# A change to a kernel

A Trainium2 kernel in raw Bass. Each change is traced through the code before it is run; then its result is given, and at the end why.

## The inputs

From the reference program:

~~~python
D_MODEL = 1024
BATCH = 1
SEQ = 256
DEPTH = 2
HEAD_DIM = 64
N_HEADS_GDN = 6
N_HEADS_DSW = 6
N_HEADS_SB = 4
D_GDN = N_HEADS_GDN * HEAD_DIM
D_DSW = N_HEADS_DSW * HEAD_DIM
D_SB = N_HEADS_SB * HEAD_DIM
D_MIX = D_GDN + D_DSW + D_SB
CONV_WIDTH = 4
GDN_CHUNK = 64
DSW_CONFIGS = ((128, 1), (512, 4), (2048, 16))
SB_BLOCK = 128
D_FF = 2816
N_EXPERTS = 8
TOP_K = 2
MOE_D_FF = 3584
PLE_DIM = 256
N_DENSE = (DEPTH + 1) // 2
N_MOE = DEPTH // 2
RMS_EPS = 1e-6
IN_SPLITS = (D_GDN,) * 4 + (N_HEADS_GDN,) * 2 + (D_DSW,) * 3 + (D_SB,) * 3
D_IN = 4 * D_GDN + 2 * N_HEADS_GDN + 3 * D_DSW + 3 * D_SB
kernel_name = 'hybrid_gdn_dilated_stickbreaking_moe'
F32 = jnp.float32
_drawn_inputs = setup_inputs
def setup_inputs(seed: int = 0) -> dict:
    key = jax.random.key(seed)
    ks = jax.random.split(key, 24)
    def nrm(k, shape, scale):
        return scale * jax.random.normal(k, shape, F32)
    dt = jnp.exp(jax.random.uniform(ks[6], (DEPTH, N_HEADS_GDN), F32, math.log(1e-3), math.log(1e-1)))
    return {
        'x': nrm(ks[0], (BATCH, SEQ, D_MODEL), 1.0),
        'p': nrm(ks[1], (DEPTH, BATCH, SEQ, PLE_DIM), 1.0),
        'attn_norm_w': 1.0 + nrm(ks[2], (DEPTH, D_MODEL), 0.02),
        'w_in': nrm(ks[3], (DEPTH, D_MODEL, D_IN), D_MODEL ** -0.5),
        'conv_w': nrm(ks[4], (DEPTH, CONV_WIDTH, 3 * D_GDN), CONV_WIDTH ** -0.5),
        'a_log': jnp.log(jax.random.uniform(ks[5], (DEPTH, N_HEADS_GDN), F32, 1.0, 16.0)),
        'dt_bias': dt + jnp.log(-jnp.expm1(-dt)),
        'gdn_norm_w': 1.0 + nrm(ks[7], (DEPTH, HEAD_DIM), 0.02),
        'dsw_norm_w': 1.0 + nrm(ks[8], (DEPTH, HEAD_DIM), 0.02),
        'sb_norm_w': 1.0 + nrm(ks[9], (DEPTH, HEAD_DIM), 0.02),
        'w_out': nrm(ks[10], (DEPTH, D_MIX, D_MODEL), D_MIX ** -0.5),
        'ffn_norm_w': 1.0 + nrm(ks[11], (DEPTH, D_MODEL), 0.02),
        'ffn_w1': nrm(ks[12], (N_DENSE, D_MODEL, D_FF), D_MODEL ** -0.5),
        'ffn_w3': nrm(ks[13], (N_DENSE, D_MODEL, D_FF), D_MODEL ** -0.5),
        'ffn_w2': nrm(ks[14], (N_DENSE, D_FF, D_MODEL), D_FF ** -0.5),
        'router_w': nrm(ks[15], (N_MOE, D_MODEL, N_EXPERTS), D_MODEL ** -0.5),
        'moe_w1': nrm(ks[16], (N_MOE, N_EXPERTS, D_MODEL, MOE_D_FF), D_MODEL ** -0.5),
        'moe_w3': nrm(ks[17], (N_MOE, N_EXPERTS, D_MODEL, MOE_D_FF), D_MODEL ** -0.5),
        'moe_w2': nrm(ks[18], (N_MOE, N_EXPERTS, MOE_D_FF, D_MODEL), MOE_D_FF ** -0.5),
        'ple_proj': nrm(ks[19], (DEPTH, PLE_DIM, D_MODEL), PLE_DIM ** -0.5),
        'ple_norm_w': 1.0 + nrm(ks[20], (DEPTH, D_MODEL), 0.02),
        'ple_gate': nrm(ks[21], (DEPTH, D_MODEL, D_MODEL), D_MODEL ** -0.5),
        'final_norm_w': 1.0 + nrm(ks[22], (D_MODEL,), 0.02),
    }
def setup_inputs(seed=0):
    import zlib
    import numpy as np
    out = dict(_drawn_inputs(seed))
    spreads = {}
    factors = {'gdn_norm_w': 18.714,
     'dsw_norm_w': 8.245,
     'sb_norm_w': 9.881,
     'ple_norm_w': 200.0,
     'final_norm_w': 22.621,
     'ffn_norm_w': 4.719}
    for name, (base, spread) in spreads.items():
        noise = np.random.default_rng([zlib.crc32(name.encode()), seed]).standard_normal(out[name].shape)
        drawn = base * np.exp(spread * noise) if base else spread * noise
        out[name] = jnp.asarray(drawn.astype(out[name].dtype))
    for name, factor in factors.items():
        out[name] = (out[name] * factor).astype(out[name].dtype)
    return out
~~~

## The kernel

This version passes the check below. Parts that the changes do not touch are left out, as marked.

~~~python
import itertools
from contextlib import ExitStack
import numpy as np
import concourse.bass as bass
from concourse import mybir
ALU = mybir.AluOpType
ACT = mybir.ActivationFunctionType
F32 = mybir.dt.float32
F32R = mybir.dt.float32r
I32 = mybir.dt.int32
AX_X = mybir.AxisListType.X
P = 128
T, D = 256, 1024
NB = T // P
KC = D // P
DEPTH = 2
# ... lines 17 to 22 left out
NE, TOPK, MFF = 8, 2, 3584
# ... lines 24 to 30 left out
HALF = P // 2
# ... lines 32 to 45 left out
MORE = most_extra_items()
NI = NE + MORE
WHOLE0 = NS + MORE
STATIC, RUN, LAST = 1, 2, 3
ORDER = ("first", "s0", "both", "s2", "w1", "w2", "small", "last")
MEMBERS = {name: (name,) for name in ORDER} | {"both": ("ms", "mb")}
AFTER = {"first": "s0", "s0": "both", "both": "s2", "s2": "w1", "w1": "w2", "w2": "small", "small": "small"}
BEFORE = {"s0": "first", "both": "s0", "s2": "both", "w1": "s2", "w2": "w1", "small": "small", "last": "small"}
ROUND_OF = {member: name for name in ORDER for member in MEMBERS[name]}
ROWS = {"w1": WIDE, "w2": WIDE, "mb": P}
ITEM_OF = {"s0": 0, "ms": 1, "s2": 2, "w1": WHOLE0, "w2": WHOLE0 + 1, "mb": NI - 1}
# ... lines 57 to 62 stand in the diff
SLOT = 2048
FILLERS, MORE_FILLERS = 9, 8
GS, GW = 4, 384
# ... lines 66 to 68 left out
NLEV = 7
# ... lines 70 to 78 left out
        self.sem, self.k = sem, 0
# ... lines 80 to 85 left out
class Now:
    def __init__(self, phase, i=None):
        self.phase, self.i = phase, i
    def plus(self, count, per, kind, phase=None):
        phase = self.phase if phase is None else phase
        if phase in (RUN, LAST):
            return self.i * per[RUN][kind] + count
        return count
class Tiles:
    def __init__(self):
        self.at, self.filled, self.drained, self.last, self.phase = {}, 0, {"v": 0, "a": 0}, {}, 0
        self.start, self.per = {}, {}
    def counts(self):
        return dict(fill=self.filled, **self.drained)
    def add(self, key, bank, who):
        self.filled += 1
        for w in who:
            self.drained[w] += 1
        self.at[key] = dict(bank=bank, filled=self.filled, before=self.last.get(bank), phase=self.phase, wrapped=0,
                            drained={w: self.drained[w] for w in who})
        self.last[bank] = self.at[key]
# ... lines 107 to 118 left out
                tile["before"], tile["wrapped"] = self.last[tile["bank"]], 1
        at = {k: start[k] + times * n for k, n in self.per[self.phase].items()}
        self.filled = at.pop("fill")
        self.drained = at
    def count(self, kind, tile, now, back=0):
        n = tile["filled"] if kind == "fill" else tile["drained"][kind]
# ... lines 125 to 136 left out
def turn_tiles(t, occ, banks):
    for c, bank in banks:
        t.add(("T", occ, c), bank, "av")
EARLY, LATE = (0, 1), (2, 3)
# ... lines 141 to 149 left out
    def add(key, who):
        t.add(key, n[0] % 8, who)
        n[0] += 1
# ... lines 153 to 198 left out
    for key, who in (("OT", 0), ("OT", 1), ("W0", "v"), ("S", "a"), ("KS0", "v"), ("KS1", "v"), ("U", "a"), ("QS0", "a"),
                     ("QS1", "a"), ("W1", "v"), ("O0", "a"), ("O1", "v"), ("OT", 4), ("OT", 2), ("OT", 3)):
# ... lines 201 to 235 left out
def whole_now(ph):
    return rows_now(ph) > HALF
# ... lines 238 to 242 left out
def buffer_of(ph, j):
    member = member_of(ph)
    name = ROUND_OF[member]
    return MEMBERS[name].index(member) if len(MEMBERS[name]) > 1 else j % 2
def place_of(ph):
    member = member_of(ph)
    return MEMBERS[ROUND_OF[member]].index(member)
def next_members(name):
    return list(enumerate(MEMBERS[AFTER[name]])) if name in AFTER else []
def first_gather_tiles(t):
    for half in range(2):
        t.add(("GA", "first", half), 2 + half, "a")
def gathered_whole_first(name):
    return sorted(next_members(name), key=lambda n: -rows_of_item(n[1]))
def gather_tiles(t, name):
    for i, member in gathered_whole_first(name):
        for half in range(2 if whole_now(member) else 1):
# ... lines 260 to 277 stand in the diff
        for ph in members:
            t.add(("A", ph, j), 0, "a")
            if j == WEIGHED:
                t.add(("GT", ph), 7, "a")
            t.add(("TT", ph, j - 1), 6, "v")
# ... lines 283 to 288 stand in the diff
        t.add(("TT", ph, NJ - 1), 6, "v")
        for m in range(2 if whole_now(ph) else 1):
            t.add(("YY", ph, m), result_bank(ph, m), "av" if ph == "last" else "a")
    for i, _ in next_members(name):
        if i:
            t.add(("A", begun(name, i), 0), 0, "a")
        t.add(("B", begun(name, i), 0), 1, "v")
    if name != "last":
        for ph in members:
# ... lines 298 to 324 left out
    round_tiles(t, "small")
    t.close_loop(0)
    t.begin(LAST)
    round_tiles(t, "last")
    last_ple_tiles(t)
    return (t,)
def plan_loads(tiles):
    order, until, turn = [], {}, {}
    early = [0]
    def add(key, tile, signal=False, behind=None):
        order.append(key)
        if signal:
            early[0] += 1
            until[key] = ("signal", early[0])
        else:
            until[key] = ("tile", tile)
        turn[key] = tiles.at[behind or tile]["filled"]
# ... lines 342 to 362 left out
    def group(ph, j, kinds="AB"):
# ... lines 364 to 368 left out
        for half in range(2):
# ... lines 370 to 378 left out
        for ph in MEMBERS[name]:
# ... lines 380 to 383 left out
    turns, rounds = list(order), {}
    for name in ORDER[1:]:
        start = early[0]
        at = len(order)
        rest_of_round(name)
        rounds[name] = order[at:]
        if name == "small":
# ... lines 391 to 399 stand in the diff
def expert_place(key):
    kind, _, j, half = key
    return 4 * NJ + 2 * j + half if kind == "C" else 4 * j + 2 * (kind == "B") + half
# ... lines 403 to 427 left out
    put("slots", np.tile(i, (P, 1)))
# ... lines 429 to 446 left out
COL_NORM = lambda occ: occ * KC
# ... lines 448 to 452 left out
NROW = 2 * DEPTH * HG + DEPTH * 3 * HD
def build(nc, x, stream, experts, columns, rows, final_w, consts, out):
    tiles = plan_tiles()[0]
    plan = plan_loads(tiles)
    n_before, per_load = len(plan["turns"]), len(plan["rounds"]["small"])
# ... lines 458 to 469 stand in the diff
    kept_free = [n for n, key in enumerate(plan["turns"]) if key[0] == "SCRATCH"]
# ... lines 471 to 491 stand in the diff
            return ctx.enter_context(nc.sbuf_tensor(name, shape, dt))
        def sem(name):
            return ctx.enter_context(nc.semaphore(name))
        ps = ctx.enter_context(nc.psum_tensor("ps", [P, 8, 512], F32))
        with nc.sbuf_tensor("raw", [P, RING, SLOT], F32) as raw:
            pass
        wlo = sb("wlo", [P, RING, SLOT], F32R)
        with nc.sbuf_tensor("upper", [P, RING, SLOT], F32) as upper:
# ... lines 500 to 505 left out
        hn = sb("hn", [P, NB, D])
        with nc.sbuf_tensor("attn", [P, 2 * KC * T], F32) as attn:
# ... lines 508 to 510 left out
        with nc.sbuf_tensor("scores", [P, 4 * T + 384], F32) as scores:
# ... lines 512 to 528 left out
        def area(name, start=0, width=None):
            a, w = place[name]
            return work[:, a + start:a + start + (w - start if width is None else width)]
# ... lines 532 to 534 left out
        def col(n):
            return cols[:, n:n + 1]
        ident, ones = cc("ident"), cc("ones")
# ... lines 538 to 547 left out
        coupling, small_t, small, outer = (area("xc", 256 * i, 256) for i in range(4))
# ... lines 549 to 574 left out
        def part(start, width):
            return work[:, start:start + width]
# ... lines 577 to 580 left out
        ms = [part(512 * i, 512) for i in range(2)]
        mg = [part(1024 + 512 * i, 512) for i in range(2)]
        beside = SPARE + 2 * SLOT
        pick, pickg = ([part(at, 256).rearrange("p (b s) -> p b s", b=NB) for at in ats]
                       for ats in ((4096, beside + D), (4352, beside + D + 256)))
# ... lines 586 to 591 stand in the diff
        def some(width):
            taken[0] += width
            return part(taken[0] - width, width)
# ... lines 595 to 614 left out
        x_small = attn[:, 0:KC * HALF].rearrange("p (k s) -> p k s", s=HALF)
        x_rows_of = {HALF: x_small} | {n: attn[:, at:at + KC * n].rearrange("p (k s) -> p k s", s=n) for n, at in ((WIDE, 512), (P, 2560))}
        turned_gated = [attn[:, 1536 + 512 * i:2048 + 512 * i] for i in range(2)]
        finw = cc("levels", 0, D)
# ... lines 619 to 624 stand in the diff
        s_hi, s_lo = sem("weights_upper_part_ready"), sem("weights_split")
        s_free = {"v": sem("psum_drained_by_vector"), "a": sem("psum_drained_by_scalar")}
        s_out = sem("output_written")
        s_vstep, s_astep, s_pstep = sem("vector_step"), sem("scalar_step"), sem("gpsimd_step")
        s_sumsq, s_rstd = sem("row_squares_summed"), sem("row_rstd_ready")
# ... lines 630 to 662 left out
        def bank(key, start=0, width=512):
            return ps[:, tiles.at[key]["bank"], start:start + width]
        def through(count, now, kind, phase=None):
            return count if now is None else now.plus(count, per, kind, phase)
        def filled(eng, key, now=None, back=0):
            tile = tiles.at[key]
            eng.wait_ge(s_fill, through(tiles.count("fill", tile, now, back), now, "fill", tile["phase"]))
        def drained(eng, key, who, now=None, back=0):
            tile = tiles.at[key]
            eng.wait_ge(s_free[who], through(tiles.count(who, tile, now, back), now, who, tile["phase"]))
        class Split:
# ... lines 674 to 683 left out
            def behind(self, key, most=RING):
                now = tiles.at[key]["filled"]
# ... lines 686 to 690 left out
                        self.one_more()
        def landed_slot(n):
            n = slot_of(n)
# ... lines 694 to 705 stand in the diff
        def landed(eng, n, it=None):
            eng.wait_ge(s_land[slot_of(n)], through(16 * loads_of_slot(n), it, "land"))
        def split_upper(n, it=None):
            landed(nc.scalar, n, it)
            nc.scalar.copy(upper_slot(n), landed_slot(n)).then_inc(s_hi, 1)
        def split_lower(n, it=None):
            nc.vector.wait_ge(s_hi, splits_through(n))
            nc.vector.tensor_tensor(lower_slot(n), landed_slot(n), upper_slot(n).bitcast(F32),
                                    ALU.subtract).then_inc(s_lo, 1)
        def ready(eng, key):
            eng.wait_ge(s_lo, splits_through(load_at[key]))
        def upper_ready(eng, key):
            eng.wait_ge(s_hi, splits_through(load_at[key]))
        def weights(key, start, width):
            n = load_at[key]
            return upper_slot(n)[:, start:start + width], lower_slot(n)[:, start:start + width]
# ... lines 722 to 739 left out
        def _(sp):
# ... lines 741 to 744 left out
            def load(src, order, n, now=None):
                for before in in_slot_before(n):
                    kind, what = plan["until"][order[before]]
                    if kind == "tile":
                        filled(sp, what, now)
                    else:
                        sp.wait_ge(s_used, through(what, now, "used"))
                sp.dma_start(landed_slot(n), src).then_inc(s_land[slot_of(n)], 16)
            def expert_slot(e, key):
                if e is None:
                    return experts[expert_place(key)]
                return experts[bass.ds(e * per_load + expert_place(key), 1), :, :].rearrange("a p f -> (a p) f")
# ... lines 757 to 763 left out
            def inverses_out_and_in(L):
# ... lines 765 to 768 left out
                sp.wait_ge(s_sinv, 2 * L + 2)
                sp.dma_start(diagonal_blocks(xt_rows), square(small_t)).then_inc(s_sout[1], 16)
                for i, (to, source) in enumerate(((xi, x_inv_rows), (xt, xt_rows))):
                    sp.wait_ge(s_sout[i], 16 * L + 16)
                    sp.dma_start(to.rearrange("p (s i) -> p s i", i=P), rows_of_systems(source)).then_inc(s_xin[i], 16)
            for n in range(n_stream):
# ... lines 775 to 778 left out
                if n == 2:
                    sp.dma_start(cst[:, P:NCONST], consts[:, P:NCONST]).then_inc(s_cst, 16)
# ... lines 781 to 784 left out
            for n in range(n_stream, n_before + ITEM_RING):
                if slot_of(n) >= 2 * RING and n < n_stream + ITEM_RING:
                    sp.wait_ge(s_hn, NB)
                load(expert_slot(None, static[n]), static, n)
            expert = {"s0": None}
            for n in range(n_before + ITEM_RING, n_run + ITEM_RING):
                key = static[n] if n < n_run else plan["rounds"]["small"][n - n_run]
                member = member_of(key[1])
# ... lines 793 to 798 stand in the diff
            with sp.Fori(0, rounds) as r:
                here, following = expert_of(r + LOOPED), expert_of(r + (LOOPED + 1))
                for k in range(ITEM_RING, per_load + ITEM_RING):
# ... lines 802 to 811 stand in the diff
                for m, signal in enumerate((s_resa, s_resv)):
                    sp.wait_ge(signal, b + 1)
                    sp.dma_start(out[P * b:P * b + P, 512 * m:512 * m + 512],
                                 res[:, b, 512 * m:512 * m + 512]).then_inc(s_out, 16)
            sp.wait_ge(s_out, 16 * 2 * NB)
        @block.gpsimd
        def _(pool):
            st = Count(s_pstep)
            def rstd(occ):
                pool.wait_ge(s_sumsq, 2 * NB * (occ + 1))
                nc.gpsimd.tensor_tensor(area("rs", 68, 2), area("rs", 64, 2), area("rs", 66, 2),
                                        ALU.add).then_inc(st.sem, st.up())
                pool.wait_ge(st.sem, st.n)
                nc.gpsimd.tensor_scalar(area("rs", 70, 2), area("rs", 68, 2), 1.0 / D, EPS, ALU.mult,
                                        ALU.add).then_inc(st.sem, st.up())
                pool.wait_ge(st.sem, st.n)
                nc.gpsimd.tensor_tensor(area("rstd", 0, 2), area("rs", 70, 2), area("rs", 32, 2), ALU.pow).then_inc(s_rstd, 1)
# ... lines 829 to 835 left out
                nc.gpsimd.tensor_tensor(area("rs", start, width), area("ss", 32 + start, width), area("rs", 32, width),
                                        ALU.pow).then_inc(s_ors, 1)
# ... lines 838 to 906 left out
                nc.gpsimd.tensor_tensor(area("rs", column, 1), area("rs", 32, 1), area("rs", 33, 1), ALU.add)
# ... lines 908 to 914 left out
            nc.gpsimd.memset(area("rs", 32, 32), -0.5).then_inc(st.sem, st.up())
# ... lines 916 to 933 left out
        def residual_ready(eng, occ, b, m, items):
            if occ == 0:
                eng.wait_ge(s_in, 16)
            elif occ in (1, 4):
                drained(eng, ("WO", occ // 3, b, m), "v")
            elif occ == 2:
                drained(eng, ("Y2", b, m), "v")
            elif occ == 5:
                drained(eng, ("SC", "last", b, m), "v", items)
            else:
                eng.wait_ge(s_ple, 4 * (occ // 3) - 3 + 2 * m + b)
        @block.scalar
        def _(act):
# ... lines 947 to 950 left out
            def squares_of(occ, m, items=None):
                for b in range(NB):
                    residual_ready(act, occ, b, m, items)
                    nc.scalar.activation(hn[:, b, 512 * m:512 * m + 512], h[:, b, 512 * m:512 * m + 512], ACT.Square,
                                         accum_out=area("rs", 64 + 2 * m + b, 1)).then_inc(s_sumsq, 1)
            def turned_residual(occ, which, items=None):
                if occ == 0:
                    act.wait_ge(s_small, 48)
                for c in which:
                    key = ("T", occ, c)
                    filled(act, key, items)
                    for k in (2 * c, 2 * c + 1):
                        ins = nc.scalar.activation(xh[:, T * k:T * k + T], bank(key, T * (k % 2), T), ACT.Copy,
                                                   scale=col(COL_NORM(occ) + k))
                    ins.then_inc(s_free["a"], 1)
# ... lines 966 to 985 left out
            def mixers(L):
# ... lines 987 to 1116 left out
                for parity in range(2):
                    key = (f"QS{parity}", L)
                    filled(act, key)
                    for k in range(parity, HG, 2):
                        ins = nc.scalar.activation(qs[:, k * HD:k * HD + HD], bank(key, k // 2 * HD, HD), ACT.Copy,
                                                   scale=area("eg", k, 1))
# ... lines 1123 to 1141 left out
            def ple(L, items=None):
# ... lines 1143 to 1149 left out
                for m in range(2):
                    for b in range(NB):
# ... lines 1152 to 1155 left out
                        nc.scalar.activation(sig[b], bank(key), ACT.Sigmoid,
                                             scale=area("rstd", b, 1)).then_inc(s_free["a"], 1)
# ... lines 1158 to 1197 left out
            def scatter_matrix(ph, now):
                filled(act, ("GT", ph), now)
                nc.scalar.copy(back[place_of(ph)], bank(("GT", ph), 0, T)).then_inc(s_free["a"], 1)
# ... lines 1201 to 1204 left out
            def small_results(ph, now):
                filled(act, ("YY", ph, 0), now)
                nc.scalar.copy(ysb[place_of(ph)][:, 0:512], bank(("YY", ph, 0))).then_inc(s_free["a"], 1)
            def whole_results(ph, now):
                y = ysb[place_of(ph)]
                for m in range(2):
                    key = ("YY", ph, m)
                    filled(act, key, now)
                    if rows_now(ph) == P:
                        nc.scalar.copy(y[:, 512 * m:512 * m + 512], bank(key)).then_inc(s_free["a"], 1)
                        continue
                    nc.scalar.copy(y[0:WIDE, 512 * m:512 * m + 384], bank(key, 0, 384)[0:WIDE])
                    for g in range(3):
# ... lines 1218 to 1223 stand in the diff
                    for ph in MEMBERS[name]:
                        before = j - apart
                        if before > 0:
                            drained(act, ("B", ph, before), "v", now)
                        elif before == 0:
                            drained(act, ("B", own(ph, 0), 0), "v", now, 1 if name == "small" else 0)
# ... lines 1230 to 1238 stand in the diff
                    drained(act, ("B", ph, NJ - 1), "v", now)
                silu(begun(name, 0), 0, now)
                for ph in MEMBERS[name]:
                    if whole_now(ph):
# ... lines 1243 to 1252 left out
            act.wait_ge(s_tab, 1)
            rounds = act.value_load(table[0:1, NI:NI + 1], min_val=1, max_val=1 + MORE)
            with act.Fori(0, rounds) as r:
# ... lines 1256 to 1269 stand in the diff
                filled(act, ("PG", 1, b, m), items)
                if n > 1:
                    act.wait_ge(s_ple, 4 + n - 1)
                nc.scalar.activation(sig[m], bank(("PG", 1, b, m)), ACT.Sigmoid,
                                     scale=area("rstd", b, 1)).then_inc(s_free["a"], 1)
# ... lines 1275 to 1277 left out
                nc.scalar.activation(hn[:, b, 512 * m:512 * m + 512], h[:, b, 512 * m:512 * m + 512], ACT.Square,
                                     accum_out=area("rs", 64 + 2 * m + b, 1)).then_inc(s_sumsq, 1)
# ... lines 1280 to 1283 left out
            def result(b):
                act.wait_ge(s_pre, b + 1)
                act.wait_ge(s_lasts, b + 1)
                nc.scalar.activation(res[:, b, 0:512], res[:, b, 0:512], ACT.Copy, scale=area("nm", b, 1)).then_inc(s_resa, 1)
# ... lines 1288 to 1295 left out
        def _(dve):
# ... lines 1297 to 1305 left out
            def turned_residual(occ, which, items=None):
                for c in which:
                    key = ("T", occ, c)
                    drained(dve, key, "a", items)
                    for k in (2 * c, 2 * c + 1):
                        ins = nc.vector.scalar_tensor_tensor(out=xl[:, T * k:T * k + T], in0=bank(key, T * (k % 2), T),
                                                             scalar=col(COL_NORM(occ) + k),
                                                             in1=xh[:, T * k:T * k + T].bitcast(F32), op0=ALU.mult,
                                                             op1=ALU.subtract)
                    ins.then_inc(s_free["v"], 1)
# ... lines 1316 to 1322 left out
            def gates(L):
# ... lines 1324 to 1461 left out
                        nc.vector.tensor_tensor(es(L, k), es(L, k), cc("earlier"), ALU.mult).then_inc(s_sps, 1)
# ... lines 1463 to 1470 left out
                    nc.vector.scalar_tensor_tensor(out=zs(k), in0=zs(k), scalar=1.0, in1=cc("earlier"),
                                                   op0=ALU.min, op1=ALU.mult).then_inc(s_aT, 1)
# ... lines 1473 to 1556 left out
                    ins = nc.vector.tensor_tensor(vb, vb, per_head(area("rs", start + b * count, count), count), ALU.mult)
# ... lines 1558 to 1680 left out
                    ins = nc.vector.tensor_scalar(pick[0][:, b, 0:HALF], cc("slots", 0, HALF), 1.0, pos_first[:, b:b + 1], ALU.add,
                                                  ALU.is_equal)
# ... lines 1683 to 1685 left out
                    ins = nc.vector.tensor_scalar(pickg[i][:, b, :], cc("slots" if rows > HALF else "places"), of[:, 0, b:b + 1], of[:, 0, NB + b:NB + b + 1],
                                                  ALU.is_equal, ALU.mult)
# ... lines 1688 to 1694 left out
                        ins = nc.vector.tensor_scalar(pick[i][:, b, 0:rows], cc("slots", 0, rows), now_place[i][:, 0, b:b + 1], None,
                                                      ALU.is_equal)
# ... lines 1697 to 1859 left out
            def rest_of_round(name, now=None):
                members = MEMBERS[name]
                for j in range(1, NJ):
# ... lines 1863 to 1867 left out
                    if name == "s0" and j == 2:
                        places_in_items()
                        weights_of_rows(0, item_table, HALF).then_inc(s_weigh, 1)
# ... lines 1871 to 1874 left out
                if name != "last":
                    for i, _ in next_members(name):
                        product(begun(name, i), 0, now)
                    for ph in members:
                        for b in range(NB):
                            for m in range(2):
                                add_to_residual(("SC", ph, b, m), b, m, now)
# ... lines 1882 to 1897 stand in the diff
            rounds = dve.value_load(table[0:1, NI:NI + 1], min_val=1, max_val=1 + MORE)
            with dve.Fori(0, rounds) as r:
                rest_of_round("small", Now(RUN, r))
            items = Now(LAST, rounds)
            rest_of_round("last", items)
            def gated(b, m):
                n = 2 * b + m
                drained(dve, ("PG", 1, b, m), "a", items)
# ... lines 1906 to 1911 left out
            def last_rstd(b):
                dve.wait_ge(s_sumsq, 2 * NB * 6 + 2 * b + 2)
                nc.vector.tensor_tensor(area("rs", 68 + b, 1), area("rs", 64 + b, 1), area("rs", 66 + b, 1),
                                        ALU.add).then_inc(s_total, 1)
            def result(b):
                dve.wait_ge(s_root, b + 1)
                nc.vector.reciprocal(area("nm", b, 1), area("rs", 70 + b, 1)).then_inc(s_lasts, 1)
# ... lines 1919 to 1931 left out
        def _(pe):
            def opened(key, now=None):
                tile = tiles.at[key]
                before = tile["before"]
                if before is None:
                    return
                for who in before["drained"]:
                    pe.wait_ge(s_free[who], through(tiles.count(who, before, now, tile["wrapped"]), now, who, before["phase"]))
# ... lines 1940 to 1947 left out
            def turned_residual(occ, which, items=None):
                residual_ready(pe, occ, NB - 1, which[0] // 2, items)
                for c in which:
                    opened(("T", occ, c), items)
                    for q in range(4):
                        k, b = 2 * c + q // 2, q % 2
                        ins = pe.transpose(bank(("T", occ, c), P * q, P), h[:, b, P * k:P * k + P], ident)
                    ins.then_inc(s_fill, 1)
# ... lines 1956 to 1961 left out
            def chunk_ready(turned, k, items=None):
                if turned is not None and k % 2 == 0:
                    drained(pe, turned + (k // 2,), "v", items)
# ... lines 1965 to 1969 left out
            def upper_products(out, x, w, start):
                (xu, xd), (wu, _) = x, w
                pe.matmul(out, xu, wu, start=start, stop=False)
                return pe.matmul(out, xd, wu, start=False, stop=False)
            def lower_product(out, x, w, stop):
                return pe.matmul(out, x[0], w[1], start=False, stop=stop)
            def x_part(start, width):
                return xh[:, start:start + width], xl[:, start:start + width]
# ... lines 1978 to 2203 left out
                         lambda k: ps[lanes(k), tiles.at[("S", L)]["bank"], HD * (k // 2):HD * (k // 2) + HD])
# ... lines 2205 to 2411 left out
            def down(ph, j, now):
# ... lines 2413 to 2417 left out
                for half in range(2):
                    name = ("C", ph, j, half)
                    landed(pe, load_at[name], now)
                    for q in range(2):
                        c = 2 * half + q
                        start, stop = j == 0 and c == 0, j == NJ - 1 and c == 3
                        if rows_now(ph) == P:
                            for m in range(2):
                                ins = full_products(("YY", ph, m), rows[:, P * c:P * c + P],
                                                    unsplit(name, D * q + 512 * m, 512), start, stop)
                                if stop:
                                    ins.then_inc(s_fill, 1)
                        elif whole:
# ... lines 2431 to 2433 left out
                            for m in range(2):
                                ins = wide_products(("YY", ph, m), group_rows, unsplit(name, D * q + 512 * m, 512), start, stop)
                                if stop:
                                    ins.then_inc(s_fill, 1)
                        else:
                            at = P * (c % 2) + HALF * (c // 2)
                            ins = small_products(("YY", ph, 0), rows[:, at:at + HALF], unsplit(name, D * q, D), 512, start, stop)
                            if stop:
                                ins.then_inc(s_fill, 1)
                    if j < NJ - 1 or half == 0:
                        ins.then_inc(s_used, 1)
            def scattered(ph, now):
                rows, y, of_rows = rows_now(ph), ysb[place_of(ph)], back[place_of(ph)]
                drained(pe, ("GT", ph), "a", now)
                for who in ("av" if ph == "last" else "a"):
                    drained(pe, ("YY", ph, 1 if whole_now(ph) else 0), who, now)
                for b in range(NB):
                    for m in range(2):
                        opened(("SC", ph, b, m), now)
                        here = slice(0, rows) if whole_now(ph) else slice(HALF * m, HALF * m + HALF)
# ... lines 2454 to 2486 stand in the diff
                    for ph in members:
                        up("A", ph, j, now)
                        if j == WEIGHED:
                            scatter_matrix(ph, now)
                        drained(pe, ("B", own(ph, j - 1), j - 1), "v", now, 1 if name == "small" and j == 1 else 0)
                        gathers = j == NJ - 1 and ph == members[-1] and name != "last"
                        if gathers:
                            gather_ready(name, now)
                        turn(ph, j - 1, now)
                        if gathers:
# ... lines 2497 to 2502 stand in the diff
                for ph in members:
                    drained(pe, ("B", ph, NJ - 1), "v", now)
                    turn(ph, NJ - 1, now)
                    down(ph, NJ - 1, now)
                for i, member in following:
                    if i:
                        drained(pe, ("GA", begun(name, i), 1 if whole_now(member) else 0), "a", now)
# ... lines 2510 to 2517 left out
            drained(pe, ("GA", "first", 1), "a")
# ... lines 2519 to 2528 left out
            rounds = pe.value_load(table[0:1, NI:NI + 1], min_val=1, max_val=1 + MORE)
# ... lines 2530 to 2537 left out
def slot(*parts):
# ... lines 2539 to 2544 left out
def kernel(**inputs):
# ... lines 2546 to 2548 left out
    plan = plan_loads(plan_tiles()[0])
    per_load = len(plan["each"])
# ... lines 2551 to 2555 left out
    def load(key):
        kind = key[0]
        if kind == "J":
            L, g, half = key[1:]
            lo, hi = ((z0, dq0), (dv0, sq0), (sv0, sv0 + DS))[g]
            return slot(k_major(w_in[L][:, lo:hi])[:, 4 * half:4 * half + 4])
        if kind == "I":
            L, c = key[1:]
            every = np.concatenate([w_in[L][:, q0:z0], w_in[L][:, dq0:dv0], w_in[L][:, sq0:sv0]], 1)
            return slot(chunks_of(every[:, 2 * P * c:2 * P * c + 2 * P]))
        if kind in ("WO", "PG"):
            L, m, half = key[1:]
            w = k_major(a["w_out" if kind == "WO" else "ple_gate"][L][:, 512 * m:512 * m + 512])
            if kind == "WO":
                w = w[:, list(OUT_CHUNKS)]
            return slot(w[:, 4 * half:4 * half + 4])
        if kind == "w13":
            at = slice(P * key[1], P * key[1] + P)
            return slot(chunks_of(a["ffn_w1"][0][:, at]), chunks_of(a["ffn_w3"][0][:, at]))
        if kind == "w2":
            return slot(k_major(a["ffn_w2"][0][2 * P * key[1]:2 * P * key[1] + 2 * P]))
        if kind == "PP":
            return slot(k_major(a["ple_proj"][key[1]]))
        return slot(k_major(np.ascontiguousarray(a["p"][key[1], 0].T)))
    stream = np.stack([load(key) for key in plan["before"][:-FIRST] + plan["after"][plan["last"]:]])
    experts = np.empty((NE, per_load, P, SLOT), np.float32)
    for key in plan["each"]:
        n, (kind, _, j, half) = expert_place(key), key
# ... lines 2584 to 2609 left out
~~~

## The check

Each version is built for the chip and then run in the instruction-level simulator with its race detector on. The run must end, and the outputs must be finite and agree with the reference within bounds. A version can fail by a data race, a semaphore race, a deadlock, NaN or inf, wrong values, a read of memory that it has not written, or a refusal by the build. The simulator fills memory that was never written with NaN and refuses most reads of bytes that still belong to an earlier tile.

## Change 1, to the kernel above

~~~diff
--- before.py
+++ after.py
@@ -57,6 +57,8 @@
 LOOPED = 3
 FIRST = 4
 WEIGHED, CHOSEN = 3, 4
+TURNED = 1
+GATE_STEPS = {2: 0, 3: 1, 4: 2, 5: 3}
 RING, LEAD = 6, 4
 ITEM_RING = 14
 SPARE = 9280
@@ -260,18 +262,18 @@
             alone = len(MEMBERS[AFTER[name]]) == 1
             t.add(("GA", begun(name, i), half), (7, 3)[half] if alone or whole_now(member) else 2, "a")
 def scatter_tiles(t, ph):
-    banks = (2, 7, 6, 3) if ph == "last" else (3, 7, 3, 7) if ROUND_OF[ph] == "both" else (2, 3, 2, 3) if whole_now(ph) else (2, 3, 5, 7)
+    banks = (1, 6, 4, 1) if ph == "last" else (3, 7, 3, 7) if ROUND_OF[ph] == "both" else (2, 3, 2, 3) if whole_now(ph) else (2, 3, 5, 7)
     for n, (b, m) in enumerate(itertools.product(range(NB), range(2))):
         t.add(("SC", ph, b, m), banks[n], "v")
 def result_bank(ph, m):
     return (5, 2)[m] if ph == "mb" else 4 + m
 def last_ple_tiles(t):
+    t.add(("YT",), 0, "a")
     scatter_tiles(t, "last")
-    turn_tiles(t, 5, [(c, c) for c in EARLY])
-    turn_tiles(t, 5, [(2, 7), (3, 3)])
+    t.add(("Q",), 0, "av")
     for b in range(NB):
         for m in range(2):
-            t.add(("PG", 1, b, m), ((4, 5), (2, 6))[m][b], "a")
+            t.add(("PG", 1, b, m), ((2, 5), (3, 7))[b][m], "a")
 def round_tiles(t, name):
     members = MEMBERS[name]
     for j in range(1, NJ):
@@ -283,6 +285,9 @@
             if j == NJ - 1 and ph == members[-1]:
                 gather_tiles(t, name)
             t.add(("B", ph, j), 1, "v")
+            if name == "last" and j == TURNED:
+                for c, bank in enumerate((2, 3, 5, 7)):
+                    t.add(("T", 5, c), bank, "a")
     for i, _ in next_members(name)[:1]:
         t.add(("A", begun(name, i), 0), 0, "a")
     for ph in members:
@@ -391,9 +396,9 @@
             per_signal = {RUN: early[0] - start}
             early[0] = start
     at = len(order)
-    for half in range(2):
-        for m in range(2):
-            add(("PG", 1, m, half), ("PG", 1, 1, m), behind=("PG", 1, half, m))
+    for m in range(2):
+        for half in range(2):
+            add(("PG", 1, m, half), ("PG", 1, 1, m))
     return dict(before=[key for key in turns if key[0] != "SCRATCH"], turns=turns, rounds=rounds, gates=order[at:],
                 each=rounds["small"], after=rounds["last"] + order[at:], last=len(rounds["last"]), until=until, turn=turn,
                 per_signal=per_signal)
@@ -458,12 +463,13 @@
     static = plan["turns"] + [key for name in ORDER[1:-2] for key in plan["rounds"][name]]
     n_run = len(static)
     through_run = static + plan["rounds"]["small"]
-    through_last = static + plan["rounds"]["last"]
-    n_end, n_gates = len(through_last), n_run + 2 * per_load
+    in_ring = plan["gates"][2:]
+    last = plan["rounds"]["last"][:ITEM_RING] + in_ring + plan["rounds"]["last"][ITEM_RING:]
+    n_last = n_run + NI * per_load
+    through_last = dict(enumerate(static)) | {n_last + i: key for i, key in enumerate(last)}
     load_at = {key: n for n, key in enumerate(static)}
-    load_at |= {key: n for n, key in enumerate(through_last) if n >= n_run}
+    load_at |= {key: n for n, key in through_last.items() if n >= n_last}
     load_at |= {key: n for n, key in enumerate(through_run) if n >= n_run}
-    load_at |= {key: n_gates + g for g, key in enumerate(plan["gates"])}
     assert per_load % ITEM_RING == 0
     laps = per_load // ITEM_RING
     n_stream = n_before - FIRST
@@ -471,21 +477,26 @@
     freed = [(n_stream + k) % RING for k in range(RING)]
     ring_of_items = [slot for k in freed[:4] for slot in (k, RING + k)] + [2 * RING, 2 * RING + 1]
     ring_of_items += [slot for k in freed[4:] for slot in (k, RING + k)]
+    free_slots = [ring_of_items[(n_run + k - n_stream) % ITEM_RING] for k in range(ITEM_RING)]
+    last_slots = []
+    for key in last:
+        last_slots.append(free_slots.pop(0))
+        if key not in in_ring:
+            free_slots.append(last_slots[-1])
     def slot_of(n):
         if n < n_stream:
             return n % RING
-        if n >= n_gates:
-            return freed[n - n_gates]
+        if n >= n_last:
+            return last_slots[n - n_last]
         return ring_of_items[(n - n_stream) % ITEM_RING]
     def loads_before(n):
-        return range(n) if n < n_gates else itertools.chain(range(n_end), range(n_gates, n))
+        return range(n) if n < n_last else itertools.chain(range(n_run), range(n_last, n))
     def last_load_before(slot, n):
         found = [m for m in loads_before(n) if (m % RING + RING == slot if m < n_stream and RING <= slot < 2 * RING else slot_of(m) == slot)]
         return found[-1] if found else None
     def in_slot_before(n):
-        slots = (slot_of(n), slot_of(n) + RING) if n >= n_gates else (slot_of(n),)
-        found = [m for m in (last_load_before(slot, n) for slot in slots) if m is not None]
-        return [max(found)] if found else []
+        found = last_load_before(slot_of(n), n)
+        return [] if found is None else [found]
     per = {RUN: dict(tiles.per[RUN], land=16 * laps, used=plan["per_signal"][RUN], items=1)}
     with ExitStack() as ctx:
         def sb(name, shape, dt=F32):
@@ -586,6 +597,9 @@
         back = [part(at, 256) for at in (4608, beside + D + 512)]
         logits = part(4608, 256)[0:NE]
         ysb = [part(at, D) for at in (4864, beside)]
+        h_turned = [attn[:, at:at + T] for at in (*range(2560, 4096, T), 512, 512 + T)]
+        y_turned, y_gated = attn[:, 0:512], attn[:, 1024:1536]
+        gate_slots = [part(beside, SLOT), hn.rearrange("p b c -> p (b c)")]
         def ple_part(b, m):
             return part(2048 + D * b + 512 * m, 512)
         taken = [5888]
@@ -619,6 +633,8 @@
         res = part(4096, NB * D).rearrange("p (b c) -> p b c", b=NB)
         s_in, s_small, s_cst = sem("x_landed"), sem("small_inputs_landed"), sem("constants_landed")
         s_fw = sem("final_weight_landed")
+        s_gate_in = [sem(f"gate_weights_landed_{g}") for g in range(2)]
+        s_gate = sem("gate_weights_scaled")
         s_land = [sem(f"weights_landed_{i}") for i in range(ITEM_RING)]
         s_fill = sem("psum_filled")
         s_used = sem("weights_used_within_a_tile")
@@ -694,12 +710,13 @@
             if n < 2 * RING:
                 return (raw if n < RING else upper)[:, n % RING, :]
             return part(SPARE + SLOT * (n - 2 * RING), SLOT)
+        def gate_slot(g):
+            return gate_slots[g] if g < 2 else landed_slot(load_at[plan["gates"][g]])
         def lower_slot(n):
             return wlo[:, slot_of(n), :]
         def upper_slot(n):
             return whi[:, slot_of(n), :]
         def splits_through(n):
-            n = n if n < n_stream else n_stream + n - n_gates
             return n + 1 - sum(m <= n for m in kept_free)
         def loads_of_slot(n):
             return 1 + sum(slot_of(m) == slot_of(n) and m not in kept_free for m in loads_before(n))
@@ -793,6 +810,9 @@
                 if len(expert) == 1 and member not in expert:
                     sp.wait_ge(s_tab, 1)
                 if member not in expert:
+                    if member == "w2":
+                        filled(sp, ("SC", "mb", 1, 1))
+                        sp.dma_start(gate_slot(0), stream[n_stream - DEPTH]).then_inc(s_gate_in[0], 16)
                     expert[member] = expert_of(LOOPED if member == "small" else ITEM_OF[member])
                 load(expert_slot(expert[member], key), through_run, n)
             rounds = sp.value_load(table[0:1, NI:NI + 1], min_val=1, max_val=1 + MORE)
@@ -802,10 +822,12 @@
                     key = plan["rounds"]["small"][k % per_load]
                     load(expert_slot(following if k >= per_load or "+" in key[1] else here, key), through_run, n_run + k, Now(RUN, r))
             last_expert = expert_of(rounds + LOOPED)
-            for n in range(n_run + ITEM_RING, n_end):
-                load(expert_slot(last_expert, through_last[n]), through_last, n, Now(LAST, rounds))
-            for g in range(len(plan["gates"])):
-                load(stream[n_stream - DEPTH + g], through_last, n_gates + g, Now(LAST, rounds))
+            filled(sp, ("GA", "small+0", 0), Now(LAST, rounds))
+            sp.dma_start(gate_slot(1), stream[n_stream - DEPTH + 1]).then_inc(s_gate_in[1], 16)
+            for n in range(n_last + ITEM_RING, n_last + len(last)):
+                key = through_last[n]
+                load(expert_slot(last_expert, key) if key[0] != "PG" else stream[n_stream - DEPTH + plan["gates"].index(key)],
+                     through_last, n, Now(LAST, rounds))
             filled(sp, ("WO", 1, 1, 1))
             sp.dma_start(finw, final_w).then_inc(s_fw, 16)
             for b in range(NB):
@@ -1218,6 +1240,15 @@
                         ins = nc.scalar.copy(y[GROUP * g:GROUP * g + GROUP, 512 * m + 384:512 * m + 512],
                                              bank(key, P * g, P)[WIDE:P])
                     ins.then_inc(s_free["a"], 1)
+            def scaled_gate(g, now):
+                if g < 2:
+                    act.wait_ge(s_gate_in[g], 16)
+                else:
+                    landed(act, load_at[plan["gates"][g]], now)
+                for q in range(4):
+                    w = gate_slot(g)[:, 512 * q:512 * q + 512]
+                    ins = nc.scalar.activation(w, w, ACT.Copy, scale=col(COL_NORM(5) + 4 * (g % 2) + q))
+                ins.then_inc(s_gate, 1)
             def rest_of_round(name, now=None):
                 apart = 3 - len(MEMBERS[name])
                 for j in range(1, NJ):
@@ -1230,9 +1261,21 @@
                         silu(ph, j, now)
                         if j == WEIGHED:
                             scatter_matrix(ph, now)
+                    if name == "last" and j == TURNED:
+                        for c in range(4):
+                            filled(act, ("T", 5, c), now)
+                            for k in (2 * c, 2 * c + 1):
+                                ins = nc.scalar.copy(h_turned[k], bank(("T", 5, c), T * (k % 2), T))
+                            ins.then_inc(s_free["a"], 1)
+                        scaled_gate(0, now)
+                    if name == "last" and j == 3:
+                        scaled_gate(1, now)
+                    if name == "last" and j == 4:
+                        scaled_gate(2, now)
+                        scaled_gate(3, now)
                 if name == "last":
                     filled(act, ("YY", "last", 0), now)
-                    nc.scalar.copy(ysb[0][0:HALF, 0:512], bank(("YY", "last", 0))[0:HALF]).then_inc(s_free["a"], 1)
+                    nc.scalar.copy(ysb[0][:, 0:T], bank(("YY", "last", 0), 0, T)).then_inc(s_free["a"], 1)
                     return
                 gathered(name, now)
                 for ph in MEMBERS[name]:
@@ -1256,14 +1299,16 @@
                 rest_of_round("small", Now(RUN, r))
             items = Now(LAST, rounds)
             rest_of_round("last", items)
-            for n in range(n_gates, n_gates + 2):
-                split_upper(n, items)
-            turned_residual(5, EARLY, items)
-            squares_of(5, 0, items)
-            squares_of(5, 1, items)
-            turned_residual(5, LATE, items)
-            for n in range(n_gates + 2, n_gates + 4):
-                split_upper(n, items)
+            filled(act, ("YT",), items)
+            nc.scalar.copy(y_turned, bank(("YT",))).then_inc(s_free["a"], 1)
+            for b in range(NB):
+                for m in range(2):
+                    residual_ready(act, 5, b, m, items)
+                    nc.scalar.activation(attn[:, 2560:3072], h[:, b, 512 * m:512 * m + 512], ACT.Square,
+                                         accum_out=area("rs", 64 + 2 * m + b, 1)).then_inc(s_sumsq, 1)
+            nc.scalar.activation(area("rs", 59, 1), area("rs", 33, 1), ACT.Sigmoid)
+            filled(act, ("Q",), items)
+            nc.scalar.copy(y_gated[:, 0:T], bank(("Q",), 0, T)).then_inc(s_free["a"], 1)
             act.wait_ge(s_rstd, 6)
             def gate_and_squares(b, m, between=None):
                 n = 2 * b + m
@@ -1882,16 +1927,12 @@
                     return
                 ph = "last"
                 filled(dve, ("YY", ph, 0), now)
-                nc.vector.tensor_copy(ysb[0][HALF:P, 0:512], bank(("YY", ph, 0))[HALF:P]).then_inc(s_free["v"], 1)
-                for n in range(n_gates, n_gates + 2):
-                    split_lower(n, now)
+                nc.vector.tensor_copy(ysb[0][:, T:512], bank(("YY", ph, 0), T, T)).then_inc(s_free["v"], 1)
                 for b in range(NB):
                     for m in range(2):
                         add_to_residual(("SC", ph, b, m), b, m, now)
-                for which in (EARLY, LATE):
-                    turned_residual(5, which, now)
-                for n in range(n_gates + 2, n_gates + 4):
-                    split_lower(n, now)
+                filled(dve, ("Q",), now)
+                nc.vector.tensor_copy(y_gated[:, T:512], bank(("Q",), T, T)).then_inc(s_free["v"], 1)
             for name in ORDER[1:-2]:
                 rest_of_round(name)
             dve.wait_ge(s_tab, 1)
@@ -2454,33 +2495,50 @@
                         at = 512 * m if whole_now(ph) else 0
                         pe.matmul(bank(("SC", ph, b, m)), of_rows[here, P * b:P * b + P], y[here, at:at + 512], start=True,
                                   stop=True).then_inc(s_fill, 1)
-            def last_ple(it):
-                scattered("last", it)
-                turned_residual(5, EARLY, it)
-                def gate_half(b, m, half):
-                    key, name = ("PG", 1, b, m), ("PG", 1, m, half)
+            def turned_rows(it):
+                drained(pe, ("SC", "small", 1, 1), "v", it)
+                for c in range(4):
+                    opened(("T", 5, c), it)
+                    for q in range(4):
+                        k, b = 2 * c + q // 2, q % 2
+                        ins = pe.transpose(bank(("T", 5, c), P * q, P), h[:, b, P * k:P * k + P], ident)
+                    ins.then_inc(s_fill, 1)
+            def gate_of_earlier(g, it):
+                m, half = g // 2, g % 2
+                if g == 0:
+                    drained(pe, ("T", 5, 3), "a", it)
+                pe.wait_ge(s_gate, g + 1)
+                for b in range(NB):
                     if half == 0:
-                        opened(key, it)
-                    upper_ready(pe, name)
+                        opened(("PG", 1, b, m), it)
                     for q in range(4):
                         k = 4 * half + q
-                        if (b, m) == (0, 0):
-                            chunk_ready(("T", 5), k, it)
-                        upper_products(bank(key), x_part(T * k + P * b, P), weights(name, 512 * q, 512), k == 0)
-                    ready(pe, name)
-                    for q in range(4):
-                        k = 4 * half + q
-                        ins = lower_product(bank(key), x_part(T * k + P * b, P), weights(name, 512 * q, 512), k == KC - 1)
-                    if half:
-                        ins.then_inc(s_fill, 1)
-                for m in range(2):
-                    for b in range(NB):
-                        gate_half(b, m, 0)
-                    if m == 0:
-                        turned_residual(5, LATE, it)
+                        pe.matmul(bank(("PG", 1, b, m)), h_turned[k][:, P * b:P * b + P], gate_slot(g)[:, 512 * q:512 * q + 512],
+                                  start=(k == 0), stop=False)
+            def last_ple(it):
+                for who in "av":
+                    drained(pe, ("YY", "last", 0), who, it)
+                opened(("YT",), it)
+                for q in range(4):
+                    ins = pe.transpose(bank(("YT",), P * q, P), ysb[0][:, P * q:P * q + P], ident)
+                ins.then_inc(s_fill, 1)
+                scattered("last", it)
+                drained(pe, ("YT",), "a", it)
+                opened(("Q",), it)
+                for k in range(KC):
+                    at = P * (k % 4) + HALF * (k // 4)
+                    for m in range(2):
+                        w = gate_slot(2 * m + k // 4)[:, 512 * (k % 4):512 * (k % 4) + 512]
+                        ins = pe.matmul(bank(("Q",))[HALF * m:HALF * m + HALF], y_turned[:, at:at + HALF], w, start=(k == 0),
+                                        stop=(k == KC - 1))
+                ins.then_inc(s_fill, 1)
+                for who in "av":
+                    drained(pe, ("Q",), who, it)
                 for b in range(NB):
                     for m in range(2):
-                        gate_half(b, m, 1)
+                        here = slice(HALF * m, HALF * m + HALF)
+                        pe.matmul(bank(("PG", 1, b, m)), back[0][here, P * b:P * b + P], y_gated[here], start=False,
+                                  stop=True).then_inc(s_fill, 1)
             def rest_of_round(name, now=None):
                 members, following = MEMBERS[name], next_members(name)
                 for j in range(1, NJ):
@@ -2497,6 +2555,10 @@
                             gather(name, now)
                         up("B", ph, j, now)
                         down(ph, j - 1, now)
+                        if name == "last" and j == TURNED:
+                            turned_rows(now)
+                        if name == "last" and j in GATE_STEPS:
+                            gate_of_earlier(GATE_STEPS[j], now)
                 for i, member in following[:1]:
                     drained(pe, ("GA", begun(name, i), 1 if whole_now(member) else 0), "a", now)
                     up("A", begun(name, i), 0, now)
~~~

### Trace

1. Hunks in order.
- `TURNED = 1`, `GATE_STEPS`: constants.
- Tile plan: SC "last" banks (1,6,4,1); new YT and Q in bank 0; PG banks b0:(2,3), b1:(5,7), read as `((2,5),(3,7))[b][m]`; T,5,c in banks 2,3,5,7 after B(last,1), drained by "a" only.
- plan_loads: gate order becomes (m0h0, m0h1, m1h0, m1h1).
- `in_ring`, `last`, `n_last`, `last_slots`, `slot_of`, `loads_before`, `in_slot_before`.
- New views `h_turned`, `y_turned`, `y_gated` in `attn`; `gate_slots` = `part(beside, SLOT)` and `hn`.
- Semaphores `s_gate_in[0..1]`, `s_gate`; `gate_slot`; `splits_through` simplified.
- SP: gate 0 DMA before "w2", gate 1 DMA after the loop, last loads rewritten.
- ACT: `scaled_gate`, T copies, YY column split, YT and Q copies, squares into `attn[:, 2560:3072]`, a Sigmoid into rs[59].
- DVE: YY column split, Q copy; splits and `turned_residual(5)` removed.
- PE: `turned_rows`, `gate_of_earlier`, new `last_ple`.

2. Banks, correcting step 1: `((2,5),(3,7))[b][m]` gives (0,0)→2, (0,1)→5, (1,0)→3, (1,1)→7. T,5,c sits in 2,3,5,7, so each PG's `before` is a T tile, unless a later tile takes the bank. The round plan has `if j == WEIGHED: t.add(("GT", ph), 7, "a")` for every member, "last" included. T,5,3 is added at j=1, GT at j=3, so PG(1,1,1) has `before` = GT("last") in bank 7. PE order: j=3 `scatter_matrix` fills GT, ACT drains it at j=3. PG(1,1,1) has m=1, opened at g=2, j=4, through `opened`, which waits for the GT drain. PG m=0 (banks 2, 3) opens at j=2. GT's own `before` is T,5,3, already drained by `drained(pe, ("T",5,3), "a")` at g=0. Bank 7 is used in sequence. SC "last" uses 1, 6, 4, 1, YY "last" uses 4, none of them 2/3/5/7; `gather_tiles("last")` adds nothing as "last" is not in AFTER.

3. Counter order. PE fills: B(1), then down(0) with no fill, then T×4: matches the plan. ACT drains: A(1), T×4, A(2): matches. Tail PE: YY, YT, SC×4, Q, PG×4. ACT: YY, YT, Q, PG. DVE: YY, SC×4, Q. All agree with `last_ple_tiles`.

4. Slots. `last` = 14 keys, 2 gates, the rest. `free_slots` starts with the slots that loads n_run..n_run+13 use, which are the ones the loop prefetched (per_load % 14 == 0). Indices 0..13 take f0..f13 and return them; index 14 and 15 (gates 2, 3) take f0, f1 for good; the rest cycles over f2..f13. `loads_before(n)` chains range(n_run) and range(n_last, n), so `loads_of_slot(n_last+i)` equals `loads_of_slot(n_run+i)` for i<14; `Now(LAST, rounds)` adds rounds·16·laps. The prefetched load in the last trip is number base+rounds·laps+1 in its slot: consistent. Gate 2 waits on the `until` of key last[0], gate 3 on last[1].

5. Does `load_at` collide? The order is last keys (n ≥ n_last), then small keys; the keys carry the phase name. The first 14 keys of "last" include any ("A","last",1..) loads, while group 0 belongs to "small+0". Lines that fix the order are left out.

6. Deadlock? Gate 2 is issued once last[0] is consumed, early in the round; ACT waits for it at j=4. SP's `filled(sp, ("GA","small+0",0), Now(LAST, rounds))`: the tile has phase RUN, so `plus` gives rounds·per + count, where count comes from `tiles.count` (lines 125–136 left out). If count is the first-trip value n, the wait is rounds·per+n, the fill one trip beyond the final one (trip rounds−1 gives (rounds−1)·per+n). The passing loop uses `back=1` for `name == "small" and j == 1` and `back=0` for "last" on the same "small+0" tile, in `drained(pe, ("B", own(ph, j-1), j-1), "v", now, ...)`. That usage means back=0 under LAST names the final trip's instance, and back=1 under RUN the previous trip's. The constant agrees with count adjusting for LAST; the new waits follow that convention, as does `drained(pe, ("SC","small",1,1), "v", it)`.

7. Gate 1 DMA into `hn`. It waits for the GA fill of the final small trip, the last gather (reader of normalised rows if `hn` holds them; gather lines left out). Half 0 is the only half for a small item. Earlier ACT writes to `hn` are long past through the chain. Later: `gate_and_squares` writes `hn` by Square after `filled(act, PG)`; the first PG fill follows all Q matmuls in PE order, which are the last readers of gate_slot(1). The old `squares_of(5)` into `hn` is replaced by `attn[:, 2560:3072]`.

8. Squares into `attn[:, 2560:3072]` = h_turned[0], [1]. PE reads them in g=0 and g=2 (j=2, 4). The squares follow `filled(act, ("YT",))`, a later matmul completion, so the reads are done. Four squares write the same junk bytes back to back on ACT with no wait between: a write-after-write on one engine. In the passing code each square had a separate `hn` range. Each waits `residual_ready` on DVE's drain only, which does not follow the previous ACT square. The Trainium skill, PSUM page, gives ScalarE a strict FIFO queue; the VectorE page warns that same-engine read-after-write needs a semaphore and says nothing on write-after-write. The suspicion stays open: nothing printed waits on `s_sumsq` between them.

9. `scaled_gate` works in place, quarter by quarter on disjoint ranges; PE waits `s_gate ≥ g+1`, incremented in order g=0..3 on ACT. The scale `col(COL_NORM(5)+4*(g%2)+q)` matches k = 4·half+q. Gate 0 goes to `part(beside, SLOT)`, which holds ysb[1] (1024), pick[1], pickg[1], back[1]: 1792 ≤ 2048. It is issued after the SC("mb",1,1) fill, the last reader of ysb[1] and back[1]; only "both" has a second member.

10. `h_turned` writes at 2560..4096 and 512..1024: the mb and WIDE row areas, unused in "last", which uses x_small 0..512. `turned_gated` 1536..2560 is not overlapped. `y_turned` 0..512 overwrites x_small after the YT fill, after all `up`. `y_gated` 1024..1536 overlaps the WIDE rows only.

11. YY readers: ACT now reads columns 0:256 and DVE 256:512 of bank 4, all 128 partitions, each after only `filled(YY)`. Before, ACT read partitions 0–63 and DVE 64–127: different quadrants. DVE has no wait on ACT's drain. The Trainium skill, PSUM page, states that ScalarE-read with VectorE-read on the same bank and quadrant collides even at disjoint columns. Q repeats it: `bank(("Q",), 0, T)` on ACT and `bank(("Q",), T, T)` on DVE, both after `filled(Q)` only. Nothing printed orders either pair: a bank conflict, by the skill's rule.

12. Arithmetic. PG = h_old·Wg + back^T·(y·Wg), with the norm weight folded into Wg and rstd applied at Sigmoid. YT column P·q+partition; k → chunk k%4, half k//4, matching the small YY layout (partition half m, columns 512m). Q groups sit in different quadrants per m. PG banks see no other start between g=0 and the final add. Values look right.

13. Weighing. Slots, counts and arithmetic close. Two places stay unordered: the ACT/DVE reads of bank 4 (YY "last"), met first, then bank 0 (Q), and the repeated junk writes on ACT. The YY pair is unordered on every schedule, and the old partition split was what kept it apart. The forecast is a data race in the form of a PSUM bank conflict.

Verdict before the run: it fails with a data race (chance of passing: 40 in 100).

### Result

The version failed with a data race.

~~~text
PsumBankConflict: PSUM bank conflict (core 0): Activation READ(ps) and the earlier DVE READ(ps) both use PSUM bank 4, partitions 0-31, and nothing orders them: the earlier instruction is DVE instruction #848 and engine Activation is only synchronized with DVE instructions through #847.
Prior Instruction I-6258 : DVE TensorCopy wait:S[psum_filled]>=R[DVE_tmp_6255] out=[dt.float32@work_set+5120:[[15778, 128], [1, 256]]] in=[dt.float32@ps_set+2304:[[4096, 128], [1, 256]]]  update:S[psum_drained_by_vector]++1
Current Instruction I-4455 : ACT TensorCopy wait:S[psum_filled]>=R[Activation_tmp_4452] out=[dt.float32@work_set+4864:[[15778, 128], [1, 256]]] in=[dt.float32@ps_set+2048:[[4096, 128], [1, 256]]]  update:S[psum_drained_by_scalar]++1
~~~

## Trying a fix

Step 11 found it: DVE I-6258 reads `ps_set+2304` and Activation I-4455 `ps_set+2048`, the column halves of "YY" in bank 4, both waiting only on `psum_filled`. Splitting by partitions again separates quadrants and keeps both engines copying; the identical split of "Q" in bank 0 needs it too.

~~~diff
--- before.py
+++ after.py
@@ -1276,5 +1276,5 @@
                 if name == "last":
                     filled(act, ("YY", "last", 0), now)
-                    nc.scalar.copy(ysb[0][:, 0:T], bank(("YY", "last", 0), 0, T)).then_inc(s_free["a"], 1)
+                    nc.scalar.copy(ysb[0][0:HALF, 0:512], bank(("YY", "last", 0))[0:HALF]).then_inc(s_free["a"], 1)
                     return
                 gathered(name, now)
@@ -1309,5 +1309,5 @@
             nc.scalar.activation(area("rs", 59, 1), area("rs", 33, 1), ACT.Sigmoid)
             filled(act, ("Q",), items)
-            nc.scalar.copy(y_gated[:, 0:T], bank(("Q",), 0, T)).then_inc(s_free["a"], 1)
+            nc.scalar.copy(y_gated[0:HALF], bank(("Q",))[0:HALF]).then_inc(s_free["a"], 1)
             act.wait_ge(s_rstd, 6)
             def gate_and_squares(b, m, between=None):
@@ -1928,10 +1928,10 @@
                 ph = "last"
                 filled(dve, ("YY", ph, 0), now)
-                nc.vector.tensor_copy(ysb[0][:, T:512], bank(("YY", ph, 0), T, T)).then_inc(s_free["v"], 1)
+                nc.vector.tensor_copy(ysb[0][HALF:P, 0:512], bank(("YY", ph, 0))[HALF:P]).then_inc(s_free["v"], 1)
                 for b in range(NB):
                     for m in range(2):
                         add_to_residual(("SC", ph, b, m), b, m, now)
                 filled(dve, ("Q",), now)
-                nc.vector.tensor_copy(y_gated[:, T:512], bank(("Q",), T, T)).then_inc(s_free["v"], 1)
+                nc.vector.tensor_copy(y_gated[HALF:P], bank(("Q",))[HALF:P]).then_inc(s_free["v"], 1)
             for name in ORDER[1:-2]:
                 rest_of_round(name)
~~~

ACT keeps partitions 0-63 and DVE 64-127 of banks 4 and 0, so the two reads share no quadrant. The same 128 by 512 values are copied, and each drain count stays as planned, so PE's waits for both engines still hold. What the first message may hide is the repeated square writes in `attn`, or `res` overwriting `back[0]` while the last gate products read it. A pass is more likely than not. Chance of passing: 69 in 100.

The patched version failed with a data race.

~~~text
RaceCondition: Single-core race (core 0)
WRITE(attn) without proper synchronization with prior op WRITE(attn) which is Activation instruction #570, but this WRITE is only synchronized with Activation instructions through #568.
Prior Instruction I-4463 : ACT Activation wait:S[psum_drained_by_vector]>=R[Activation_tmp_4460] out=[dt.float32@attn_set+2560:[[4096, 128], [1, 512]], dt.float32@work_set+15696:[[15778, 128], [1, 1]]] in=[dt.float32@h_set:[[2048, 128], [1, 512]], 0, 1, 0] func=ActivationFunctionType.Square  update:S[row_squares_summed]++1
Current Instruction I-4467 : ACT Activation wait:S[psum_drained_by_vector]>=R[Activation_tmp_4464] out=[dt.float32@attn_set+2560:[[4096, 128], [1, 512]], dt.float32@work_set+15698:[[15778, 128], [1, 1]]] in=[dt.float32@h_set+512:[[2048, 128], [1, 512]], 0, 1, 0] func=ActivationFunctionType.Square  update:S[row_squares_summed]++1
~~~

### A second try, on top of the first

The bank conflict is gone, and the fault that step 8 left open now shows. Activation I-4467 writes `attn` 2560:3072 while it is synchronized only through #568; the prior I-4463, #570, writes the same bytes. Both are `Square` calls of the new loop, whose only wait is `residual_ready`, for DVE's drain. The line naming `attn[:, 2560:3072]` for all four set this off. Each square needs its own bytes: `h_turned` gives exactly four runs of 512, at 2560, 3072, 3584 and 512, all dead after the "YT" fill, so no wait is needed. A second overlap is printed: `res` spans 4096 to 6144, `back[0]` 4608 to 4864. The left-out write of `res` block 0 likely follows only block 0's gates, so ACT first waits for the last "PG" fill.

~~~diff
--- before.py
+++ after.py
@@ -1305,9 +1305,11 @@
                 for m in range(2):
                     residual_ready(act, 5, b, m, items)
-                    nc.scalar.activation(attn[:, 2560:3072], h[:, b, 512 * m:512 * m + 512], ACT.Square,
+                    at = (2560, 3072, 3584, 512)[2 * b + m]
+                    nc.scalar.activation(attn[:, at:at + 512], h[:, b, 512 * m:512 * m + 512], ACT.Square,
                                          accum_out=area("rs", 64 + 2 * m + b, 1)).then_inc(s_sumsq, 1)
             nc.scalar.activation(area("rs", 59, 1), area("rs", 33, 1), ACT.Sigmoid)
             filled(act, ("Q",), items)
             nc.scalar.copy(y_gated[0:HALF], bank(("Q",))[0:HALF]).then_inc(s_free["a"], 1)
+            filled(act, ("PG", 1, 1, 1), items)
             act.wait_ge(s_rstd, 6)
             def gate_and_squares(b, m, between=None):
~~~

The four squares now touch disjoint bytes, and PE's reads of all of `h_turned` precede the "YT" fill that ACT awaits. The added "PG" wait cannot deadlock, since the last products need only the "Q" drains, both issued without it. No count changes. What remains is left-out code: the dummy Sigmoid's write to "rs" column 59, and the final scaling. Those may still hold a fault, but a pass is likelier. Chance of passing: 77 in 100.

The patched version passed the check.

The first try cured the bank conflict; the second passed the check, though it was not run on a chip. "Each square needs its own bytes" is too strong: waits on `s_sumsq` between the squares would also do. The "PG" wait guesses at left-out lines and was not run alone, so its need is unproven. It adds order: ACT's first gate now starts only after PE's last product. The dummy Sigmoid's write to `rs` column 59 is printed, not left out; what may be left out is other code that uses the column.

## Why change 1 failed

The rule is in the Trainium skill, "PSUM — Partial Sum Buffer": two engines that access one bank and 32-partition quadrant at the same time collide, reads included, even at disjoint columns. The earlier kernel split the bank by partition, `[0:HALF]` and `[HALF:P]`, so the quadrants differed.

The second fault has another rule: off TensorE, two writes to the same bytes by one engine count as ordered in the check only when a wait or an explicit drain puts the later write after the earlier one's completion; program order alone is not enough. Before the change each square wrote its own part of `hn`.

A chip could be harmed by the first fault: by that page overlapping reads raise status 1004 and mostly return wrong data, and one fill releases both copies, so they can overlap. For the squares, no printed line reads the shared bytes afterwards, so the separate ranges answer the check and no printed result depends on them.

The trace in hindsight. The forecast was right. Step 11 decided it, with the right pair, bank and rule. Step 8's open suspicion was the second fault, which the second run reported. The Q pair was never reported by a run of its own.

Step 1, "b0:(2,3), b1:(5,7)": the banks are b0:(2,5), b1:(3,7), as step 2 corrected.

Step 10, "2560..4096 ... the mb and WIDE row areas": the mb rows end at 2560 + 8·128 = 3584.

Step 12, "no other start between g=0 and the final add": banks 5 and 7 start at g=2, and GT fills bank 7 at j=3.

Steps 5, 6 and 7 rested on left-out lines; those parts stand unchanged in the patched version, which clears them in the simulator.

To carry over. When two of TensorE, ScalarE and VectorE access one PSUM bank, check that they take different 32-partition quadrants or that one waits for the other's completion. A split by columns does not keep them apart, even when both only read. Check unread outputs too: to pass the check, one engine's repeated writes to the same bytes, off TensorE, need separate ranges, or a wait or an explicit drain between them that covers the earlier write.
